# A change to a kernel

A Trainium2 kernel in raw Bass. Each change is traced through the code before it is run; then its result is given, and at the end why.

## The inputs

From the reference program:

~~~python
D_MODEL = 1024
BATCH = 1
SEQ = 256
DEPTH = 2
N_MIXERS = 4
RMS_EPS = 1e-6
D_FF = ((8 * D_MODEL // 3 + 255) // 256) * 256
DA_HEAD_DIM = 64
DA_HEADS = D_MODEL // (2 * DA_HEAD_DIM)
DA_QBLOCK = 128
RT_HEADS = 4
RT_KEY_DIM = D_MODEL // RT_HEADS
RT_VAL_DIM = 2 * RT_KEY_DIM
RT_CHUNK = 128
SG_WIDTH = 3 * D_MODEL
SG_GROUPS = 8
SG_CHUNK = 128
LRU_WIDTH = ((4 * D_MODEL // 3 + 255) // 256) * 256
LRU_BLOCK = 128
LRU_BLOCKS = LRU_WIDTH // LRU_BLOCK
CONV_WIDTH = 4
RG_C = 8.0
DEPTH_2 = 1
CHUNK = 64
N_PAST_CHUNKS = 8
BAND = (N_PAST_CHUNKS + 1) * CHUNK
ATT_HEADS = 8
ATT_HEAD_DIM = 64
ATT_WIDTH = ATT_HEADS * ATT_HEAD_DIM
MAX_REL = 256
N_REL = 2 * MAX_REL + 1
DN_HEADS = 4
DN_HEAD_DIM = 128
DN_WIDTH = DN_HEADS * DN_HEAD_DIM
CONV_K = 4
D_FF_2 = 4 * D_MODEL
EPS = 1e-6
SPLITS = [ATT_WIDTH, 2 * ATT_WIDTH, 3 * ATT_WIDTH,
          3 * ATT_WIDTH + 3 * DN_WIDTH,
          3 * ATT_WIDTH + 4 * DN_WIDTH,
          3 * ATT_WIDTH + 4 * DN_WIDTH + DN_HEADS]
def setup_inputs(seed=0):
    out = dict(first_inputs(seed))
    for name, value in second_inputs(seed + 1).items():
        if name != "x":
            out[name + "_2"] = value
    return out
def setup_inputs(seed=0):
    import zlib
    import numpy as np
    out = dict(_drawn_inputs(seed))
    spreads = {}
    factors = {'ffn1_norm': 2.981,
     'ffn2_norm': 4.856,
     'da_q_gain': 2.907,
     'da_k_gain': 2.851,
     'da_subln': 3.195,
     'rt_subln': 32.218,
     'att_q_gain_2': 3.797,
     'att_k_gain_2': 3.771,
     'att_out_gain_2': 21.867,
     'dn_out_gain_2': 32.512,
     'rel_bias_2': 7.787,
     'dn_a_log_2': 5.125,
     'ffn_norm_gain_2': 8.0}
    for name, (base, spread) in spreads.items():
        noise = np.random.default_rng([zlib.crc32(name.encode()), seed]).standard_normal(out[name].shape)
        drawn = base * np.exp(spread * noise) if base else spread * noise
        out[name] = __import__('jax').numpy.asarray(drawn.astype(out[name].dtype))
    for name, factor in factors.items():
        out[name] = (out[name] * factor).astype(out[name].dtype)
    return out
~~~

## The kernel

This version passes the check below. Parts that the changes do not touch are left out, as marked.

~~~python
from contextlib import ExitStack
import numpy as np
import concourse.bass as bass
from concourse import mybir
ALU = mybir.AluOpType
ACT = mybir.ActivationFunctionType
AX_X = mybir.AxisListType.X
F32 = mybir.dt.float32
F32R = mybir.dt.float32r
P = 128
T = 256
D = 1024
KD = D // P
EPS = 1e-6
RING = 3
BLOCK = 2048
FF = 2816
FFC = FF // 256
# ... lines 19 to 22 left out
CHUNK = 64
# ... lines 24 to 26 left out
LEVELS = 6
MASKED = -1e30
C_IDENT = 0
C_CUM = C_IDENT + P
C_LAST = C_CUM + P
C_OWN_IDENT = C_LAST + P
C_OWN_CUM = C_OWN_IDENT + CHUNK
C_LEVEL = C_OWN_CUM + CHUNK
C_END = C_LEVEL + LEVELS * CHUNK
def constants():
    j = np.arange(P)[:, None]
# ... lines 38 to 45 stand in the diff
    for n in range(LEVELS):
        half = 1 << n
        table[:, C_LEVEL + n * CHUNK:C_LEVEL + (n + 1) * CHUNK] = (
# ... lines 49 to 53 left out
    decay = np.where(dist[:, None, :] >= 0, gamma[None, :, None] ** np.maximum(dist, 0)[:, None, :], 0.0)
# ... lines 55 to 59 left out
def first_then_second_block(nc, A, out):
    ctx = ExitStack()
    with ctx:
        def sb(name, shape, dt=F32):
            return ctx.enter_context(nc.sbuf_tensor(name, shape, dt))
        def sem(name):
            return ctx.enter_context(nc.semaphore(name))
# ... lines 67 to 70 left out
        xg = sb("xg", [P, 2, D])
# ... lines 72 to 74 left out
        with nc.sbuf_tensor("relu", [P, 2, 512], F32) as relu:
# ... lines 76 to 78 left out
        square = hid[:, :, :].rearrange("p t n -> p (t n)")
# ... lines 80 to 83 left out
        table = sb("table", [P, C_END])
        room = sb("room", [P, 2 * 6144])
        rstd_row = room[:, 2 * 6144 - T:2 * 6144]
        qT = sb("qT", [P, 8, T])
        kT = sb("kT", [P, 8, T])
        bias = sb("bias", [P, 8, T])
# ... lines 90 to 113 left out
        da_proj, at = carve(0, 2, 3072)
        prob, at = carve(at, 2, 2, 384)
        prob1, at = carve(at, 384)
        mixed, at = carve(at, 2, 384)
        mixT, at = carve(at, 384)
        head_out, at = carve(at, 2, P)
        da_lam, at = carve(at, 4, DA_DH)
        lam_prod, at = carve(at, 2, DA_DH)
        subln, at = carve(at, P)
        rt_q, at = carve(0, 2, D)
        rt_k, at = carve(at, 2, D)
        rt_v, at = carve(at, 2, RT_H * RT_DV)
        rt_g, at = carve(at, 2, RT_H * RT_DV)
# ... lines 127 to 136 left out
        mx_dn, at = carve(0, 3, 2, 512)
        mx_gate, at = carve(at, 2, 512)
        mx_att, at = carve(at, 3, 2, 512)
        free = at
        conv_in, at = carve(at, 12, CONV_K - 1 + T)
        conv_v, at = carve(at, 4, T)
        conv_out = [qT[:, 4:8, :], kT[:, 4:8, :], conv_v]
        dn_qhT, dn_khT = qT[:, 4:8, :], kT[:, 4:8, :]
        prob_a = [carve(at, 384)[0], carve(at + 384, 384)[0], carve(free + 1536, 384)[0]]
# ... lines 146 to 148 left out
        def by_pair(ap):
            return ap.rearrange("p (u n) -> p u n", u=8)
        def flat(ap):
            return ap.rearrange("p a b -> p (a b)")
# ... lines 153 to 171 stand in the diff
        dn_gain = late[:, 640:768]
        gain_rows = late[0:64, 0:P]
        conv_w = sb("conv_w", [P, CONV_K * 12])
        a_log = sb("a_log", [P, DN_H])
        dt_bias = sb("dt_bias", [P, DN_H])
        att_gain = sb("att_gain", [P, 2])
        tail_w = sb("tail_w", [P, KD, 8])
# ... lines 179 to 185 stand in the diff
        ea = sb("ea", [P, DN_H])
        att_max = sb("att_max", [P, 8, 2])
        att_sum = sb("att_sum", [P, 2, 8])
        att_recip = sb("att_recip", [P, 2, 8])
        bank = [ctx.enter_context(nc.psum_tensor(f"bank{i}", [P, 512], F32)) for i in range(8)]
        ident = table[:, C_IDENT:C_IDENT + P]
# ... lines 192 to 269 left out
        mx_exprow = sem("mx_exprow")
# ... lines 271 to 275 left out
        mx_zero = sem("mx_zero")
# ... lines 277 to 284 left out
        mx_ktail = sem("mx_ktail")
        mx_back_psum = sem("mx_back_psum")
        mx_back = sem("mx_back")
        mx_gram = sem("mx_gram")
        mx_attT = sem("mx_attT")
# ... lines 290 to 292 left out
        mx_MT = sem("mx_MT")
        mx_Y = sem("mx_Y")
        mx_Ysb = sem("mx_Ysb")
        mx_Z = sem("mx_Z")
        mx_inv = sem("mx_inv")
# ... lines 298 to 303 stand in the diff
        mx_O = sem("mx_O")
        mx_SU = sem("mx_SU")
        mx_state = sem("mx_state")
# ... lines 307 to 366 left out
        def quarter(ap, b):
            return ap[:, 4 * b:4 * b + 4, :]
        def wide(ap):
            return ap.unsqueeze(2).to_broadcast([P, ap.shape[1], P])
# ... lines 371 to 374 left out
        def _(sp):
            def claim(n, turns):
                sp.wait_ge(lo_ready, n + 1 + RING * turns)
            def load_in_pair(n, w, j, c, turns=0):
                claim(n, turns)
                rows = w.rearrange("(j k p) n -> j p k n", k=4, p=P)[j]
                dst = raw[:, n % RING, :].rearrange("p (k h n) -> p k h n", k=4, h=2)
# ... lines 382 to 384 left out
            def load_in(n, w, j, col, turns=0):
                claim(n, turns)
                rows = w.rearrange("(j k p) n -> j p k n", k=4, p=P)[j]
                dst = raw[:, n % RING, :].rearrange("p (k n) -> p k n", k=4)
# ... lines 389 to 396 left out
            def load_first_half(kh):
                rows = ffn_weights[0][0].rearrange("(j k p) n -> j p k n", k=4, p=P)[0]
                dst = raw[:, 0, :].rearrange("p (k h n) -> p k h n", k=4, h=2)
# ... lines 400 to 476 left out
        def _(act):
# ... lines 478 to 521 left out
            def ffn(f, n0):
                cb = FFC * f
                def silu(c, i=0, at=4):
                    for b in range(4):
# ... lines 526 to 533 left out
                        else:
                            dst = (relu, relu, hid)[b][:, 0, b % 2 * T:b % 2 * T + T]
# ... lines 536 to 594 left out
            def read_chunk(n0, m0, m, dst, func=ACT.Copy, pair=None):
                for t in range(2):
# ... lines 597 to 602 left out
                    src = bank[(m % 3 if pair is None else pair) * 2 + t]
                    act.activation(dst[:, t, :], src[:, :], func, scale=rstd[:, t:t + 1])\
                        .then_inc(proj_read, 1)
            def da():
                n0, n1 = first["da_in"], first["da_out"]
                def read(m):
                    read_chunk(n0, 0, m, da_proj[:, :, da_cols[m]:da_cols[m] + 512], pair=da_pair[m])
# ... lines 610 to 615 left out
                def turned_q(c):
                    act.wait_ge(qk_turned, 2 * c + 1)
                    act.activation(qT[:, 2 * c:2 * c + 2, :].rearrange("p h n -> p (h n)"), bank[(6, 0, 0, 2)[c]][:, :], ACT.Copy,
                                   scale=da_gain[:, 0:1]).then_inc(qT_ready, 1)
                def exponentials(i, m):
# ... lines 621 to 623 left out
                    for b in range(2):
                        cols = slice(0, P) if b == 0 else slice(P, 384)
                        act.activation(prob[:, i % 2, m, cols], bank[6 + m][:, cols], ACT.Exp,
                                       bias=neg_max[:, i % 2, 2 * m + b:2 * m + b + 1],
# ... lines 628 to 698 left out
            def rt():
                n0, n1 = first["rt_in"], first["rt_out"]
                def turned_y(h):
                    dst, _, at = rt_yT[h]
# ... lines 703 to 739 left out
            def mix():
# ... lines 741 to 753 left out
                def silu(s):
                    act.wait_ge(mx_conv, 12 * s + 12)
                    act.activation(flat(conv_out[s]), flat(conv_out[s]), ACT.Silu).then_inc(mx_silu, 1)
# ... lines 757 to 761 left out
                def squares(s):
# ... lines 763 to 765 left out
                    act.activation(flat(sq8), flat(dn_tok[s]), ACT.Square).then_inc(mx_dnsq, 1)
                def probabilities(i):
                    act.wait_ge(mx_max, 2 * i + 2)
                    for b in range(2):
                        cols = slice(0, P) if b == 0 else slice(P, 384)
                        act.activation(prob_a[i % 3][:, cols], prob_a[i % 3][:, cols], ACT.Exp, scale=-1.0,
                                       bias=att_max[:, i, b:b + 1], accum_out=att_sum[:, b, i:i + 1])\
                                           .then_inc(mx_P, 1)
                def turned_probabilities(h):
# ... lines 775 to 777 left out
                    act.activation(probT, bank[2][:, 0:384], ACT.Copy).then_inc(mx_PT, 1)
# ... lines 779 to 793 left out
                dst = [mx_dn[:, m, :, :] for m in range(3)] + [mx_att[:, m, :, :] for m in range(3)] + [mx_gate]
                def read(m):
                    read_chunk(n0, 18, m, dst[m], ACT.Silu if m == 6 else ACT.Copy, mx_pair[m])
                for m in range(3):
# ... lines 798 to 800 left out
                    if m == 0:
                        act.wait_ge(mx_small, MX_SMALL)
                        act.activation(tail_hi[:, :, :], tail_w[:, :, :], ACT.Copy).then_inc(mx_tail_hi, 1)
                    read(m)
                act.wait_ge(mx_tail, 1)
                act.activation(tail_row, bank[6][0:8, 0:T], ACT.Copy).then_inc(mx_tail_sb, 1)
# ... lines 807 to 812 left out
                act.activation(conv_w[:, :], bank[7][:, 0:48], ACT.Copy).then_inc(mx_convw, 1)
                act.wait_ge(mx_zero, 1)
# ... lines 815 to 818 left out
                act.activation(ez, uu, ACT.Exp, scale=-1.0).then_inc(mx_exp, 1)
                act.activation(dd.rearrange("p (t h) -> p t h", t=2), tail_ab[:, :, 4:8], ACT.Exp, scale=-1.0)\
                    .then_inc(mx_exp, 1)
                act.activation(ea[:, :], a_log[:, :], ACT.Exp).then_inc(mx_exp, 1)
                act.wait_ge(mx_onep, 1)
                act.activation(ln, uu, ACT.Ln).then_inc(mx_ln, 1)
# ... lines 825 to 832 left out
                read(4)
# ... lines 834 to 836 left out
                act.wait_ge(mx_dec, 1)
                act.activation(edec, dec, ACT.Exp).then_inc(mx_etail, 1)
                act.wait_ge(mx_last_diff, 1)
# ... lines 840 to 851 stand in the diff
                squares(1)
                read(6)
                for c in range(2):
                    act.wait_ge(mx_aT_psum, 2 * c + 1)
                    act.activation(flat(qT[:, 2 * c:2 * c + 2, :]), bank[2 - 2 * c][:, :], ACT.Copy, scale=att_gain[:, 0:1])\
                        .then_inc(mx_aq, 1)
                for s in range(2):
                    for t in range(2):
                        act.wait_ge(mx_back_psum, 2 * s + t + 1)
                        act.activation((dn_qhT, dn_khT)[s][:, :, t * P:t * P + P], by_four(bank[4 + s * 2 + t][:, :]),
                                       ACT.Copy).then_inc(mx_back, 1)
                probabilities(0)
                turned_probabilities(0)
                probabilities(1)
                for n in range(1, LEVELS):
                    act.wait_ge(mx_Y, n)
# ... lines 868 to 893 stand in the diff
                split(n1 + 4)
                split(n1 + 5)
            act.sem_inc(proj_read, 6)
# ... lines 897 to 905 left out
            act.dma_start(table[:, P:], A["c_table"][:, P:]).then_inc(table_full, 16)
# ... lines 907 to 923 left out
        def _(pool):
# ... lines 925 to 939 left out
            def da():
# ... lines 941 to 947 left out
                pool.tensor_copy(diag_bias, bias[:, :, 0:P]).then_inc(bias_full, 1)
                pool.wait_ge(bias_full, 17)
                def q_squares(half):
# ... lines 951 to 953 left out
                    for t in range(2):
                        q = da_proj[:, t, half * 512:half * 512 + 512]
                        pool.tensor_tensor(xg[:, t, 0:512], q, q, ALU.mult).then_inc(qk_square, 1)
# ... lines 957 to 995 left out
            def mix():
# ... lines 997 to 1001 left out
                pool.memset(bias[0:CHUNK, :, 0:CHUNK], MASKED).then_inc(mx_bias, 1)
                pool.wait_ge(mx_bias, 17)
                def att_squares(s):
# ... lines 1005 to 1013 left out
                    pool.tensor_tensor(att_rs[:, at], att_ss[:, at], neghalf[:, 0:16], ALU.pow).then_inc(qk_rnorm, 1)
                att_squares(0)
                att_squares(1)
                for s in range(2):
                    pool.wait_ge(mx_dnss, s + 1)
                    link(pool.tensor_scalar(dn_ss[:, s, :], dn_ss[:, s, :], EPS, None, ALU.add))
                    ins = pool.tensor_tensor(dn_rstd[:, s, :], dn_ss[:, s, :], neghalf[:, 0:8], ALU.pow)
                    if s == 0:
                        link(ins)
# ... lines 1023 to 1035 stand in the diff
                pool.wait_ge(mx_MT, 4)
                for t in range(2):
                    pool.tensor_tensor(by_four(mx_gate[:, t, :]), by_four(mx_gate[:, t, :]),
                                       dn_gain[:, :].unsqueeze(1).to_broadcast([P, 4, P]), ALU.mult)\
                                           .then_inc(mx_gate_gain, 1)
                pool.wait_ge(mx_aoss, 2)
                link(pool.tensor_scalar(meansq[:, :], head_ss[:, :], 1.0 / 512, EPS, ALU.mult, ALU.add))
# ... lines 1043 to 1045 left out
                pool.tensor_tensor(dn_rstd[:, 0, :], dn_ss[:, 0, :], neghalf[:, 0:8], ALU.pow).then_inc(mx_or, 1)
# ... lines 1047 to 1056 left out
        def _(dve):
# ... lines 1058 to 1066 left out
            def split(n, turns=0):
                dve.wait_ge(hi_ready, n + 1 + RING * turns)
                dve.tensor_tensor(w_lo[:, n % RING, :], raw[:, n % RING, :], w_hi[:, n % RING, :].bitcast(F32),
                                  ALU.subtract).then_inc(lo_ready, 1)
# ... lines 1071 to 1114 left out
            def norm(g, scale=None, n=None):
                def lo(half):
                    for k in range(4 * half, 4 * half + 4):
                        dve.wait_ge(xt_hi_ready, 8 * g + k + 1)
                        dve.scalar_tensor_tensor(xT_lo[:, k, :], turned_x(k), gain_of(g, k), xT_hi[:, k, :].bitcast(F32),
                                                 ALU.mult, ALU.subtract).then_inc(xt_lo_ready, 1)
# ... lines 1121 to 1150 left out
            def ffn(f, n0):
# ... lines 1152 to 1183 left out
                last = FFC - 2
# ... lines 1185 to 1190 left out
            def da():
# ... lines 1192 to 1210 left out
                def mix_maps(h):
# ... lines 1212 to 1216 left out
                    for b in range(2):
                        cols = slice(0, P) if b == 0 else slice(P, 384)
                        last = dve.tensor_scalar(prob1[:, cols], prob[:, h % 2, 1, cols], recip_lam[:, b:b + 1],
# ... lines 1220 to 1238 left out
                def maxima(i):
                    for m in range(2):
                        dve.wait_ge(scores_ready, 2 * i + m + 1)
                        if i >= 2 and m == 0:
                            dve.wait_ge(da_exp, 4 * (i - 1))
                        for b in range(2):
                            cols = slice(0, P) if b == 0 else slice(P, 384)
                            dve.tensor_reduce(neg_max[:, i % 2, 2 * m + b:2 * m + b + 1], bank[6 + m][:, cols],
                                              AX_X, ALU.max, negate=True).then_inc(da_max, 1)
# ... lines 1248 to 1352 left out
            def mix():
# ... lines 1354 to 1356 left out
                def log_decay():
                    dve.wait_ge(mx_exp, 3)
                    dve.tensor_scalar(uu, ez, 1.0, None, ALU.add).then_inc(mx_onep, 1)
                    link(dve.tensor_scalar(beta, dd, 1.0, None, ALU.add))
                    dve.reciprocal(beta, beta).then_inc(mx_beta, 1)
# ... lines 1362 to 1375 left out
                def convolve(s):
                    dve.wait_ge(mx_conv_in, s + 1)
                    dve.wait_ge(mx_conv_in2, s + 1)
                    for j in range(1, CONV_K):
                        for k in range(4):
# ... lines 1381 to 1385 left out
                            dst = conv_out[s][:, k, :]
                            dve.scalar_tensor_tensor(dst, conv_in[:, c, j:j + T], conv_w[:, 12 * j + c:12 * j + c + 1],
                                                     dst, ALU.mult, ALU.add).then_inc(mx_conv, 1)
                def att_sum_squares(u):
                    dve.wait_ge(qk_square, 8 + u + 1)
                    dve.tensor_reduce(att_ss[:, 8 * u:8 * u + 8], att_square.rearrange("p (g d) -> p g d", d=AT_DH),
                                      AX_X, ALU.add).then_inc(qk_sumsq, 1)
# ... lines 1393 to 1399 left out
                def sum_squares(s):
                    dve.wait_ge(mx_dnsq, s + 1)
                    dve.tensor_reduce(dn_ss[:, s, :], sq8, AX_X, ALU.add).then_inc(mx_dnss, 1)
                def level_mask(n):
                    if n > 2:
                        dve.wait_ge(mx_Y, n - 2)
                    dve.tensor_tensor(dn_MT[n % 2], dn_AT, level[n], ALU.mult).then_inc(mx_MT, 1)
                def maxima(i):
                    dve.wait_ge(mx_S, i + 1)
                    if i >= 3:
                        dve.wait_ge(mx_PT_psum, i - 2)
                    for b in range(2):
                        cols, first_key = ((slice(0, P), P - 1), (slice(P, 384), T - 1))[b]
                        biased_maximum(prob_a[i % 3][:, cols], bank[i % 2][:, cols], bias[:, i, first_key::-1],
                                       att_max[:, i, b:b + 1]).then_inc(mx_max, 1)
                def att_out(g):
# ... lines 1416 to 1418 left out
                    for t in range(2):
                        dve.tensor_tensor(att_y[:, t, g * 256:g * 256 + 256].rearrange("p (g d) -> p g d", d=AT_DH),
# ... lines 1421 to 1452 stand in the diff
                    split(n0 + 2 + u)
                    if u == 1:
                        dve.wait_ge(mx_tail_hi, 1)
                        dve.tensor_tensor(tail_lo[:, :, :], tail_w[:, :, :], tail_hi[:, :, :].bitcast(F32), ALU.subtract)\
                            .then_inc(mx_tail_lo, 1)
                dve.wait_ge(mx_ab, 2)
                link(dve.tensor_tensor(by_t(zz), tail_ab[:, :, 0:4], each_t(dt_bias[:, :]), ALU.add))
                dve.scalar_tensor_tensor(uu, zz, -1.0, zz, ALU.mult, ALU.max).then_inc(mx_abs, 1)
# ... lines 1461 to 1470 left out
                dve.tensor_copy(dec, bank[6][:, 16:24]).then_inc(mx_dec, 1)
                convolve(1)
# ... lines 1473 to 1478 stand in the diff
                    for r in halves:
                        last = dve.tensor_tensor(quarter(dn_LT, b)[r], by_four(bank[4 + b][:, :])[r, :, r],
                                                 dec[r, 4 * b:4 * b + 4].unsqueeze(2).to_broadcast([CHUNK, 4, CHUNK]),
                                                 ALU.subtract)
                link(last)
                dve.tensor_scalar(flat(dn_LT), flat(dn_LT), 0.0, None, ALU.min).then_inc(mx_diff, 1)
# ... lines 1485 to 1488 left out
                dve.wait_ge(mx_etail, 2)
                link(dve.tensor_tensor(bed, beta, edec, ALU.mult))
# ... lines 1491 to 1497 stand in the diff
                dve.tensor_tensor(flat(dn_AT), flat(dn_LT), bank[2][:, :], ALU.mult).then_inc(mx_masked, 1)
                sum_squares(0)
                att_normalise(0)
                att_normalise(1)
                for t in range(2):
                    dve.wait_ge(mx_tok_psum, 4 + t + 1)
                    dve.tensor_tensor(quarter(dn_vbeta, t), by_four(bank[4 + t][:, :]), wide(beta[:, 4 * t:4 * t + 4]), ALU.mult)\
                        .then_inc(mx_vbeta, 1)
                sum_squares(1)
                for s in range(2):
                    dve.wait_ge(mx_dnr, s + 1)
                    dve.wait_ge(mx_tok, 4)
                    dve.tensor_tensor(dn_tok[s], dn_tok[s], wide(dn_rstd[:, s, :]), ALU.mult).then_inc(mx_dnn, 1)
# ... lines 1511 to 1517 left out
                dve.wait_ge(mx_gram, 1)
                link(dve.tensor_tensor(flat(dn_AT), flat(dn_AT), bank[4][:, :], ALU.mult))
                dve.tensor_tensor(dn_X, dn_AT, level[0], ALU.mult).then_inc(mx_N0, 1)
                dve.wait_ge(mx_N0, 1)
                link(dve.tensor_tensor(dn_XT, own_idents, dn_X, ALU.subtract))
                level_mask(1)
                dve.wait_ge(mx_N0T, 1)
# ... lines 1525 to 1531 stand in the diff
                    if n == 4:
# ... lines 1533 to 1566 stand in the diff
                        at = (slice(None), slice(4 * p, 4 * p + 4), slice(t * P, t * P + P))
                        dve.tensor_tensor(xT_lo[at], by_four(bank[b + t][:, :]), xT_hi[at].bitcast(F32), ALU.subtract)\
                            .then_inc(yT_lo, 1)
                turned_output(0, 0)
                for t in range(2):
                    dve.wait_ge(mx_osq, t + 1)
                    dve.tensor_reduce(dn_ss[:, 0, 4 * t:4 * t + 4], by_four(square[:, t * 512:t * 512 + 512]), AX_X,
                                      ALU.add).then_inc(mx_oss, 1)
# ... lines 1575 to 1601 left out
        def _(pe):
# ... lines 1603 to 1619 left out
            def in_block(n, j, banks, turns=0, norm=None, done=None):
                wait_block(n, turns)
                hi, lo = by_four(w_hi[:, n % RING, :]), by_four(w_lo[:, n % RING, :])
                for t in range(2):
                    if norm is not None and j == 0 and t == 1:
                        turn(norm, 1)
                    tok = slice(t * P, t * P + P)
# ... lines 1627 to 1634 left out
            def out_block(n, lhs, k0, start, stop, turns=0, norm=None, accs=range(4)):
# ... lines 1636 to 1638 left out
                for q in accs:
                    if q == 3 and norm is not None:
                        turn(norm, 0)
                    tok = slice(q % 2 * P, q % 2 * P + P)
# ... lines 1643 to 1766 left out
            def da():
                n0 = first["da_in"]
                both = ident_r.unsqueeze(1).to_broadcast([P, 2, P])
                def out_part(h, q):
# ... lines 1771 to 1778 left out
                    tok = slice(q % 2 * P, q % 2 * P + P)
# ... lines 1780 to 1785 left out
                def half_block(u, t):
# ... lines 1787 to 1795 left out
                    tok = slice(t * P, t * P + P)
# ... lines 1797 to 1966 left out
            def mix():
# ... lines 1968 to 2000 left out
                def to_tokens(s):
                    pe.wait_ge(mx_silu, s + 1)
                    for t in range(2):
                        for h in range(4):
                            tr = pe.transpose(bank[4 + s % 2 * 2 + t][:, h * P:h * P + P],
                                              conv_out[s][:, h, t * P:t * P + P], ident)
                        tr.then_inc(mx_tok_psum, 1)
# ... lines 2008 to 2031 left out
                def values_2(h):
# ... lines 2033 to 2035 left out
                    v = mx_att[:, 2, :, h * AT_DH:h * AT_DH + AT_DH]
                    o = [bank[3][:, h % 4 * P + t * AT_DH:h % 4 * P + (t + 1) * AT_DH] for t in range(2)]
# ... lines 2038 to 2074 stand in the diff
                            tr = pe.transpose(bank[b + t][:, k * P:k * P + P], src[:, t, k * P:k * P + P], ident)
                        tr.then_inc(yT_psum, 1)
                for m in range(7):
                    for j in range(2):
# ... lines 2079 to 2095 left out
                        elif m == 4:
                            pe.wait_ge(mx_g, 1)
                            pe.wait_ge(table_full, 32)
                            pe.matmul(bank[6][:, 16:24], cum, gg, start=True, stop=True).then_inc(mx_cum, 1)
                        elif m == 5 and j == 0:
                            pe.wait_ge(mx_dec, 1)
                            pe.matmul(bank[6][:, 24:32], last_row, dec, start=True, stop=True).then_inc(mx_last, 1)
                            pe.wait_ge(mx_conv_in, 3)
# ... lines 2104 to 2115 stand in the diff
                            to_tokens(2)
                        if j == 0 and m > 3:
                            pe.wait_ge(proj_read, 6 + 2 * (18 + m))
# ... lines 2119 to 2136 left out
                for b, rhs in ((4, dn_khT), (7, dn_qhT)):
                    for u in range(8):
                        for r in halves:
                            tok = slice(u // 4 * P + r.start, u // 4 * P + r.stop)
                            mm = pe.matmul(bank[b][r, u * CHUNK:u * CHUNK + CHUNK], dn_khT[:, u % 4, tok],
                                           rhs[:, u % 4, tok], start=True, stop=True)
                    mm.then_inc(mx_gram, 1)
# ... lines 2144 to 2150 left out
                for n in range(1, LEVELS):
                    pe.wait_ge(mx_MT, n)
                    if n == 1:
                        pe.wait_ge(mx_inv0, 1)
                    else:
                        pe.wait_ge(mx_inv, 2 * n - 3)
                    by_chunk(bank[4], dn_MT[n % 2], dn_X).then_inc(mx_Y, 1)
# ... lines 2158 to 2194 stand in the diff
                pe.wait_ge(mx_y, 4)
                turn_output(1, dn_y, 6)
                out_block(n1 + 1, (xT_hi, xT_lo), 2, False, False, accs=(1, 2, 3))
# ... lines 2198 to 2239 left out
~~~

## The check

Each version is built for the chip and then run in the instruction-level simulator with its race detector on. The run must end, and the outputs must be finite and agree with the reference within bounds. A version can fail by a data race, a semaphore race, a deadlock, NaN or inf, wrong values, a read of memory that it has not written, or a refusal by the build. The simulator fills memory that was never written with NaN and refuses most reads of bytes that still belong to an earlier tile. The race detector takes semaphore waits and drains, with what follows from them, as order. Queue order serves between TensorE's matmuls and transposes, except in the row-tile case below; on another engine it does not order a compute instruction's write after an earlier compute instruction's read, whatever the distance. It also counts as data races, when nothing orders them, two engines on one PSUM bank and 32-partition quadrant, reads included; two matmuls from different row tiles of one tiling mode into one bank and quadrant; and two Pool instructions in which different Q7 cores both read or both write the same 16 partitions, the cores being counted from each operand's start partition. A wait on an engine's compute instruction covers its earlier compute instructions. Most reads of SBUF or PSUM bytes last written under another tensor's name are refused, padding included.

## Change 1, to the kernel above

~~~diff
--- before.py
+++ after.py
@@ -38,8 +38,8 @@
     i = np.arange(P)[None, :]
     table = np.zeros((P, C_END), np.float32)
     table[:, C_IDENT:C_IDENT + P] = i == j
-    table[:, C_CUM:C_CUM + P] = (j <= i) & (j // CHUNK == i // CHUNK)
-    table[:, C_LAST:C_LAST + P] = j == (i // CHUNK) * CHUNK + CHUNK - 1
+    table[:, C_CUM:C_CUM + P] = j <= i
+    table[:, C_LAST:C_LAST + P] = j == P - 1
     jc, ic = j % CHUNK, i[:, :CHUNK]
     table[:, C_OWN_IDENT:C_OWN_IDENT + CHUNK] = ic == jc
     table[:, C_OWN_CUM:C_OWN_CUM + CHUNK] = jc <= ic
@@ -153,19 +153,24 @@
         dn_tok = [by_pair(room[:, s * 1024:s * 1024 + 1024]) for s in range(3)]
         dn_kbe, dn_ktail, dn_vbeta = dn_tok
         dn_AT = by_pair(room[:, free:free + 512])
-        dn_attT = by_pair(room[:, free + 1024:free + 1536])
+        dn_attT = by_pair(room[:, 5120:6144])
         dn_X = by_pair(room[:, free + 2048:free + 2560])
         dn_XT = by_pair(flat(conv_v)[:, 0:512])
         dn_LT = by_pair(xg[:, 0, 0:512])
         dn_exprow = by_pair(xg[:, 1, :])
-        dn_Y = by_pair(flat(dn_khT)[:, 0:512])
-        dn_val = by_pair(room[:, free:free + 1024])
-        dn_kcT = [by_pair(room[:, free + 2048 + c * 512:free + 2560 + c * 512]) for c in range(2)]
-        dn_state, dn_vnew = [xg[:, 0, 0:512], flat(kT[:, 4:6, :])], xg[:, 0, 512:1024]
+        dn_Y = by_pair(room[:, free + 512:free + 1024])
+        halves = [slice(0, CHUNK), slice(CHUNK, P)]
+        first_half, second_half = halves
+        dn_cross_LT = by_pair(xg[first_half, 0, 512:1024])
+        dn_cross_AT = by_pair(flat(conv_v)[first_half, 512:1024])
+        dn_XT_whole = by_pair(flat(dn_khT))
+        dn_val = room[:, free:free + 512]
+        dn_kcT = room[:, free + 2560:free + 3072].rearrange("p (h n) -> p h n", h=4)
+        dn_state = xg[:, 0, 0:512]
+        dn_vnew = [xg[:, 0, 512:1024], room[:, free + 2048:free + 2560]]
         dn_y = room[:, 0:1024].rearrange("p (t n) -> p t n", t=2)
         sq8 = by_pair(square)
         dn_MT = [by_pair(square[:, 0:512]), by_pair(square[:, 512:1024])]
-        halves = [slice(0, CHUNK), slice(CHUNK, P)]
         att_y = mx_att[:, 0, :, :]
         out_gain = late[:, 0:512]
         conv_row = late[0:CONV_K * 12, 512:640]
@@ -179,7 +184,7 @@
         tail_hi = sb("tail_hi", [P, KD, 8], F32R)
         tail_lo = sb("tail_lo", [P, KD, 8], F32R)
         small = sb("small", [P, 24, 8])
-        (ab, zz, ez, uu, ln, dd, gg, beta, dec, etail, edec, bed, dn_ss, dn_rstd, att_ss, att_rs) = (
+        (neg_dec, zz, ez, uu, ln, dd, gg, beta, dec, etail, edec, bed, dn_ss, dn_rstd, att_ss, att_rs) = (
             [small[:, n, :] for n in range(12)] + [small[:, n:n + 2, :] for n in (12, 14)]
             + [small[:, n:n + 4, :].rearrange("p a b -> p (a b)") for n in (16, 20)])
         tail_ab = sb("tail_ab", [P, 2, 8])
@@ -298,6 +303,11 @@
         mx_val = sem("mx_val")
         mx_valsb = sem("mx_valsb")
         mx_kc = sem("mx_kc")
+        mx_cross_LT = sem("mx_cross_LT")
+        mx_cross_AT = sem("mx_cross_AT")
+        mx_cross_att = sem("mx_cross_att")
+        mx_cross_Y = sem("mx_cross_Y")
+        mx_cross_X = sem("mx_cross_X")
         mx_qd = sem("mx_qd")
         mx_KS = sem("mx_KS")
         mx_vnew = sem("mx_vnew")
@@ -840,12 +850,16 @@
                 act.activation(etail, etail, ACT.Exp).then_inc(mx_etail, 1)
                 act.wait_ge(mx_rows, 1)
                 act.wait_ge(mx_diff, 1)
-                for b in range(2):
-                    act.activation(flat(quarter(dn_exprow, b)), bank[4 + b][:, :], ACT.Exp).then_inc(mx_exprow, 1)
+                act.activation(flat(quarter(dn_exprow, 1)), bank[5][:, :], ACT.Exp).then_inc(mx_exprow, 1)
                 act.activation(flat(dn_LT), flat(dn_LT), ACT.Exp).then_inc(mx_exprow, 1)
                 split(n0 + 13)
+                for u in range(8):
+                    at = u % 4 * P + CHUNK
+                    cross = act.activation(dn_cross_LT[:, u, :], bank[4 + u // 4][first_half, at:at + CHUNK], ACT.Exp,
+                                           bias=neg_dec[first_half, u:u + 1])
+                cross.then_inc(mx_cross_LT, 1)
+                read(5)
                 tokens(0)
-                read(5)
                 silu(2)
                 squares(0)
                 tokens(1)
@@ -868,26 +882,27 @@
                     act.activation(flat(dn_Y), bank[4][:, :], ACT.Copy).then_inc(mx_Ysb, 1)
                     if n <= 3:
                         split(n1 + n - 1)
+                    if n + 1 == LEVELS:
+                        probabilities(6)
                     turned_probabilities(n)
-                    probabilities(n + 1)
-                probabilities(7)
-                act.wait_ge(mx_val, 1)
-                for b in (1, 0):
-                    if b == 0:
-                        act.wait_ge(mx_vnew, 1)
-                    act.activation(flat(quarter(dn_val, b)), bank[4 + b][:, :], ACT.Copy).then_inc(mx_valsb, 1)
+                    probabilities(n + 1 if n + 1 < LEVELS else 7)
                 turned_probabilities(6)
+                act.wait_ge(mx_Z, 2 * LEVELS - 1)
+                act.activation(dn_XT_whole[first_half, :, second_half], by_pair(bank[5][first_half, :]), ACT.Copy,
+                               scale=-1.0).then_inc(mx_cross_X, 1)
                 turned_probabilities(7)
+                act.wait_ge(mx_val, 2)
+                act.activation(dn_val, bank[5][:, :], ACT.Copy).then_inc(mx_valsb, 1)
                 act.wait_ge(mx_ao, 4)
                 for t in range(2):
                     act.activation(relu[:, 0, :], att_y[:, t, :], ACT.Square, accum_out=head_ss[:, t:t + 1])\
                         .then_inc(mx_aoss, 1)
                     act.wait_ge(mx_aoss, t + 1)
-                act.wait_ge(mx_O, 2)
+                act.wait_ge(mx_O, 1)
                 act.wait_ge(mx_dnss, 2)
                 act.activation(square[:, 0:512], bank[4][:, :], ACT.Square).then_inc(mx_osq, 1)
                 turned_output(0, 0)
-                act.wait_ge(mx_O, 4)
+                act.wait_ge(mx_O, 2)
                 act.activation(square[:, 512:1024], bank[5][:, :], ACT.Square).then_inc(mx_osq, 1)
                 turned_output(1, 6)
                 split(n1 + 3)
@@ -1023,13 +1038,16 @@
                         ins = pool.tensor_scalar(dn_rstd[:, 0, :], dn_rstd[:, 0, :], DN_D ** -0.5, None, ALU.mult)
                     ins.then_inc(mx_dnr, 1)
                 pool.wait_ge(mx_back_psum, 4)
-                pool.tensor_tensor(dn_kbe, dn_tok[1], wide(bed), ALU.mult).then_inc(mx_ktail, 1)
-                pool.wait_ge(mx_ktail, 1)
-                pool.tensor_tensor(dn_ktail, dn_tok[1], wide(etail), ALU.mult).then_inc(mx_ktail, 1)
-                pool.wait_ge(mx_MT, 2)
-                pool.tensor_tensor(dn_qhT[:, :, 0:P], dn_qhT[:, :, 0:P], quarter(dn_exprow, 0), ALU.mult)\
+                pool.tensor_tensor(quarter(dn_kbe, 1), quarter(dn_tok[1], 1), wide(bed[:, 4:8]), ALU.mult)\
                     .then_inc(mx_ktail, 1)
-                pool.wait_ge(mx_MT, 3)
+                pool.tensor_tensor(quarter(dn_ktail, 0), quarter(dn_tok[1], 0), wide(etail[:, 0:4]), ALU.mult)\
+                    .then_inc(mx_ktail, 1)
+                pool.wait_ge(mx_ktail, 2)
+                pool.memset(dn_attT[second_half, :, first_half], 0.0).then_inc(mx_zero, 1)
+                pool.wait_ge(mx_zero, 2)
+                pool.wait_ge(mx_gram, 4)
+                pool.memset(dn_XT_whole[second_half, :, first_half], 0.0).then_inc(mx_zero, 1)
+                pool.wait_ge(mx_zero, 3)
                 pool.tensor_tensor(dn_qhT[:, :, P:T], dn_qhT[:, :, P:T], quarter(dn_exprow, 1), ALU.mult)\
                     .then_inc(mx_qd, 1)
                 pool.wait_ge(proj_read, 6 + 2 * 25)
@@ -1421,32 +1439,6 @@
                                           bank[3][:, :].rearrange("p (h t d) -> p t h d", h=4, t=2)[:, t],
                                           att_recip[:, t, 4 * g:4 * g + 4].unsqueeze(2).to_broadcast([P, 4, AT_DH]),
                                           ALU.mult).then_inc(mx_ao, 1)
-                def new_values(n):
-                    t, r = n // 2, slice(n % 2 * CHUNK, n % 2 * CHUNK + CHUNK)
-                    if n == 0:
-                        dve.wait_ge(mx_val, 1)
-                        dve.tensor_copy(dn_vnew[r, :], bank[4][r, :]).then_inc(mx_vnew, 1)
-                    else:
-                        if n == 1:
-                            dve.wait_ge(mx_valsb, 2)
-                        dve.wait_ge(mx_KS, n)
-                        if n >= 2:
-                            dve.wait_ge(mx_O, n - 1)
-                        dve.tensor_tensor(dn_vnew[r, :], flat(quarter(dn_val, t))[r, :], bank[6][r, :], ALU.subtract)\
-                            .then_inc(mx_vnew, 1)
-                def new_state(n):
-                    t, last = n // 2, n % 2 * CHUNK + CHUNK - 1
-                    dve.wait_ge(mx_SU, n + 1)
-                    if n == 0:
-                        dve.tensor_copy(dn_state[0], bank[7][:, :]).then_inc(mx_state, 1)
-                    else:
-                        dve.wait_ge(mx_O, n)
-                        for h in range(4):
-                            at = slice(h * P, h * P + P)
-                            dve.wait_ge(mx_state, 4 * (n - 1) + 1)
-                            decay = dn_exprow[:, 4 * t + h, last:last + 1]
-                            dve.scalar_tensor_tensor(dn_state[n % 2][:, at], dn_state[(n - 1) % 2][:, at], decay, bank[7][:, at],
-                                                     ALU.mult, ALU.add).then_inc(mx_state, 1)
                 norm(6, None, n0 + 1)
                 dve.memset(conv_in[:, :, 0:3], 0.0).then_inc(mx_zero, 1)
                 for u in range(6):
@@ -1473,6 +1465,7 @@
                 att_sum_squares(0)
                 dve.wait_ge(mx_dec, 1)
                 dve.wait_ge(mx_last, 1)
+                dve.tensor_scalar(neg_dec, dec, -1.0, None, ALU.mult)
                 dve.tensor_tensor(etail, bank[6][:, 24:32], dec, ALU.subtract).then_inc(mx_last_diff, 1)
                 dve.wait_ge(mx_rows, 1)
                 for b in range(2):
@@ -1491,7 +1484,7 @@
                 att_sum_squares(2)
                 att_sum_squares(3)
                 dve.wait_ge(table_full, 32)
-                dve.wait_ge(mx_exprow, 3)
+                dve.wait_ge(mx_exprow, 2)
                 link(dve.tensor_tensor(dn_LT, dn_LT, sum_mask, ALU.mult))
                 dve.wait_ge(mx_rows, 2)
                 dve.wait_ge(mx_conv, 36)
@@ -1525,7 +1518,9 @@
                 dve.tensor_tensor(dn_X, own_idents, by_pair(bank[5][:, :]), ALU.subtract).then_inc(mx_inv0, 1)
                 maxima(1)
                 dve.wait_ge(mx_gram, 2)
-                dve.tensor_tensor(flat(dn_attT), flat(dn_LT), bank[7][:, :], ALU.mult).then_inc(mx_attT, 1)
+                for r in halves:
+                    own = dve.tensor_tensor(dn_attT[r, :, r], dn_LT[r], by_pair(bank[7][r, :]), ALU.mult)
+                own.then_inc(mx_attT, 1)
                 for n in range(1, LEVELS):
                     if n + 1 < LEVELS:
                         level_mask(n + 1)
@@ -1533,34 +1528,52 @@
                         att_out(0)
                     elif n > 1:
                         split(n1 + min(n - 2, 2))
-                    for z, (dst, src) in enumerate(((dn_X, bank[5]), (dn_XT, bank[6]))):
-                        if z or n + 1 < LEVELS:
-                            dve.wait_ge(mx_Z, min(2 * n - 1 + z, 2 * LEVELS - 3))
+                    if n + 1 < LEVELS:
+                        for z, (dst, src) in enumerate(((dn_X, bank[5]), (dn_XT, bank[6]))):
+                            dve.wait_ge(mx_Z, 2 * n - 1 + z)
                             if n > 1:
                                 dve.wait_ge(mx_inv, 2 * n - 3 + z)
                             dve.tensor_tensor(flat(dst), flat(dst), src[:, :], ALU.subtract).then_inc(mx_inv, 1)
-                        elif n + 1 == LEVELS:
-                            maxima(6)
-                            maxima(7)
-                    if n + 1 < LEVELS:
+                        if n == 1:
+                            dve.wait_ge(mx_gram, 3)
+                            dve.wait_ge(mx_cross_LT, 1)
+                            dve.tensor_tensor(dn_cross_AT, dn_cross_LT, by_pair(bank[7][first_half, :]), ALU.mult)\
+                                .then_inc(mx_cross_AT, 1)
                         maxima(n + 1)
-                new_values(0)
-                dve.wait_ge(mx_val, 2)
-                dve.wait_ge(mx_inv, 2 * LEVELS - 3)
-                for b in (1, 0):
-                    dve.tensor_copy(flat(dn_kcT[b]), bank[6 + b][:, :]).then_inc(mx_kc, 1)
-                new_state(0)
+                    else:
+                        maxima(6)
+                        maxima(7)
+                        dve.wait_ge(mx_Z, 2 * n - 1)
+                        dve.wait_ge(mx_inv, 2 * n - 3)
+                        dve.tensor_tensor(dn_X[first_half], dn_X[first_half], by_pair(bank[5][first_half, :]), ALU.subtract)\
+                            .then_inc(mx_inv, 1)
+                        dve.wait_ge(mx_Z, 2 * n)
+                        dve.wait_ge(mx_inv, 2 * n - 2)
+                        for r in halves:
+                            own = dve.tensor_tensor(dn_XT_whole[r, :, r], dn_XT[r], by_pair(bank[6][r, :]), ALU.subtract)
+                        own.then_inc(mx_inv, 1)
+                dve.wait_ge(mx_Y, LEVELS)
+                dve.tensor_tensor(dn_Y[second_half], by_pair(bank[4][second_half, :]),
+                                  beta[second_half, :].unsqueeze(2).to_broadcast([CHUNK, 8, CHUNK]), ALU.mult)\
+                    .then_inc(mx_cross_Y, 1)
+                dve.wait_ge(mx_gram, 4)
+                dve.tensor_tensor(dn_attT[first_half, :, second_half], dn_cross_LT, by_pair(bank[7][first_half, :]), ALU.mult)\
+                    .then_inc(mx_cross_att, 1)
+                dve.wait_ge(mx_val, 1)
+                dve.tensor_copy(dn_vnew[0], bank[4][:, :]).then_inc(mx_vnew, 1)
                 att_out(1)
-                new_values(1)
-                new_state(1)
-                new_values(2)
+                dve.wait_ge(mx_val, 3)
+                dve.tensor_copy(flat(dn_kcT), bank[6][:, :]).then_inc(mx_kc, 1)
+                dve.wait_ge(mx_SU, 1)
+                dve.tensor_copy(dn_state, bank[7][:, :]).then_inc(mx_state, 1)
+                dve.wait_ge(mx_KS, 1)
+                dve.wait_ge(mx_valsb, 1)
+                dve.tensor_tensor(dn_vnew[1], dn_val, bank[6][:, :], ALU.subtract).then_inc(mx_vnew, 1)
                 dve.wait_ge(mx_aor, 1)
                 dve.wait_ge(mx_ao, 4)
                 for t in range(2):
                     dve.scalar_tensor_tensor(att_y[:, t, :], att_y[:, t, :], head_rstd[:, t:t + 1], out_gain[:, :],
                                              ALU.mult, ALU.mult).then_inc(mx_ay, 1)
-                new_state(2)
-                new_values(3)
                 def turned_output(p, b):
                     for t in range(2):
                         dve.wait_ge(yT_hi, 8 + 2 * p + t + 1)
@@ -2038,37 +2051,18 @@
                     pe.matmul(o[0], probT[:, 0:P], v[:, 0, :], start=True, stop=True)
                     pe.matmul(o[1], probT[:, P:T], v[:, 0, :], start=True, stop=False)
                     pe.matmul(o[1], probT[:, T:384], v[:, 1, :], start=False, stop=True).then_inc(mx_AV, 1)
-                def recur(n):
-                    t, r = n // 2, slice(n % 2 * CHUNK, n % 2 * CHUNK + CHUNK)
-                    tok = slice(t * P + r.start, t * P + r.stop)
-                    if n:
-                        if n == 1:
-                            pe.wait_ge(mx_kc, 2)
-                            pe.wait_ge(mx_qd, 1)
-                        pe.wait_ge(mx_state, 4 * (n - 1) + 1)
-                        for h in range(4):
-                            mm = pe.matmul(bank[6][r, h * P:h * P + P], dn_kcT[n % 2][:, 4 * t + h, :],
-                                           dn_state[(n - 1) % 2][:, h * P:h * P + P], start=True, stop=True)
-                        mm.then_inc(mx_KS, 1)
-                        for h in range(4):
-                            at = slice(h * P, h * P + P)
-                            pe.matmul(bank[4 + t][r, at], dn_qhT[:, h, tok], dn_state[(n - 1) % 2][:, at],
-                                      start=h == 0, stop=False)
-                    else:
-                        pe.wait_ge(mx_kc, 1)
-                    pe.wait_ge(mx_vnew, n + 1)
-                    if n < 3:
-                        for h in range(4):
-                            mm = pe.matmul(bank[7][:, h * P:h * P + P], dn_ktail[r, 4 * t + h, :],
-                                           dn_vnew[r, h * P:h * P + P], start=True, stop=True)
-                        mm.then_inc(mx_SU, 1)
-                    if n == 0:
-                        pe.wait_ge(mx_valsb, 2)
+                def cross_gram(rhs):
+                    for u in range(8):
+                        tok = [slice(u // 4 * P + r.start, u // 4 * P + r.stop) for r in halves]
+                        mm = pe.matmul(bank[7][first_half, u * CHUNK:u * CHUNK + CHUNK], dn_khT[:, u % 4, tok[0]],
+                                       rhs[:, u % 4, tok[1]], start=True, stop=True)
+                    mm.then_inc(mx_gram, 1)
+                def by_head(dst, lhsT, rhs, start=True, stop=True):
                     for h in range(4):
                         at = slice(h * P, h * P + P)
-                        mm = pe.matmul(bank[4 + t][r, at], dn_attT[r, 4 * t + h, :], dn_vnew[r, at],
-                                       start=n == 0, stop=n == 0 or h == 3)
-                    mm.then_inc(mx_O, 1)
+                        mm = pe.matmul(dst[:, at], lhsT[:, h, :], rhs[:, at], start=start and (stop or h == 0),
+                                       stop=stop and (start or h == 3))
+                    return mm
                 def turn_output(p, src, b):
                     for t in range(2):
                         for k in range(4):
@@ -2104,12 +2098,12 @@
                             pe.wait_ge(mx_conv_in2, 3)
                             rows(dec, 4)
                             own_rows(beta, 2)
-                        elif m == 5:
-                            pe.wait_ge(mx_exprow, 2)
-                            to_tokens(0)
                         elif m == 6 and j == 0:
                             pe.wait_ge(mx_last_diff, 1)
                             pe.wait_ge(mx_convw, 1)
+                            pe.wait_ge(mx_exprow, 1)
+                            pe.wait_ge(mx_cross_LT, 1)
+                            to_tokens(0)
                             to_tokens(1)
                         elif m == 6:
                             pe.wait_ge(mx_tok, 2)
@@ -2158,37 +2152,63 @@
                     values_2(n - 1)
                     if n % 2:
                         pair_scores((n + 1) // 2)
+                    if n == 1:
+                        pe.wait_ge(mx_attT, 1)
+                        cross_gram(dn_khT)
+                    elif n == 2:
+                        pe.wait_ge(mx_cross_AT, 1)
+                        cross_gram(dn_qhT)
                     pe.wait_ge(mx_Ysb, n)
                     if n > 1:
                         pe.wait_ge(mx_inv, 2 * n - 2)
                     if n + 1 < LEVELS:
                         by_chunk(bank[5], dn_XT, dn_Y).then_inc(mx_Z, 1)
+                    else:
+                        for u in range(8):
+                            mm = pe.matmul(bank[5][first_half, u * CHUNK:u * CHUNK + CHUNK], dn_XT[first_half, u, :],
+                                           dn_Y[first_half, u, :], start=True, stop=True)
+                        mm.then_inc(mx_Z, 1)
                     by_chunk(bank[6], dn_Y, dn_XT).then_inc(mx_Z, 1)
                     values(n)
                 pe.wait_ge(mx_inv, 2 * LEVELS - 3)
-                pe.wait_ge(mx_ktail, 2)
-                pe.wait_ge(mx_attT, 1)
                 for u in range(8):
-                    for r in halves:
-                        mm = pe.matmul(bank[4 + u // 4][r, u % 4 * P:u % 4 * P + P], dn_XT[r, u, :], dn_vbeta[r, u, :],
-                                  start=True, stop=True)
-                mm.then_inc(mx_val, 1)
+                    mm = pe.matmul(bank[4][second_half, u * CHUNK:u * CHUNK + CHUNK], dn_cross_AT[:, u, :],
+                                   dn_X[first_half, u, :], start=True, stop=True)
+                mm.then_inc(mx_Y, 1)
                 values_2(5)
                 values(6)
+                pe.wait_ge(mx_cross_Y, 1)
+                pe.wait_ge(mx_inv, 2 * LEVELS - 2)
                 for u in range(8):
-                    for c, r in enumerate(halves):
-                        mm = pe.matmul(bank[6 + c][:, u * CHUNK:u * CHUNK + CHUNK], dn_kbe[r, u, :], dn_XT[r, u, :],
-                                       start=True, stop=True)
-                mm.then_inc(mx_val, 1)
+                    mm = pe.matmul(bank[5][first_half, u * CHUNK:u * CHUNK + CHUNK], dn_Y[second_half, u, :],
+                                   dn_XT_whole[second_half, u, second_half], start=True, stop=True)
+                mm.then_inc(mx_Z, 1)
                 values_2(6)
                 values(7)
-                recur(0)
+                pe.wait_ge(mx_zero, 3)
+                pe.wait_ge(mx_cross_X, 1)
+                for t in range(2):
+                    by_head(bank[4 + t], quarter(dn_XT_whole, t), flat(quarter(dn_vbeta, t))).then_inc(mx_val, 1)
                 values_2(7)
-                recur(1)
-                recur(2)
+                pe.wait_ge(mx_ktail, 2)
+                for h in range(4):
+                    mm = pe.matmul(bank[6][:, h * P:h * P + P], dn_kbe[:, 4 + h, :], dn_XT_whole[:, 4 + h, :],
+                                   start=True, stop=True)
+                mm.then_inc(mx_val, 1)
+                pe.wait_ge(mx_cross_att, 1)
+                pe.wait_ge(mx_vnew, 1)
+                by_head(bank[7], quarter(dn_ktail, 0), dn_vnew[0]).then_inc(mx_SU, 1)
+                by_head(bank[4], quarter(dn_attT, 0), dn_vnew[0]).then_inc(mx_O, 1)
+                pe.wait_ge(mx_kc, 1)
+                pe.wait_ge(mx_state, 1)
+                by_head(bank[6], dn_kcT, dn_state).then_inc(mx_KS, 1)
+                pe.wait_ge(mx_qd, 1)
+                pe.wait_ge(mx_valsb, 1)
+                by_head(bank[5], dn_qhT[:, :, P:T], dn_state, stop=False)
+                pe.wait_ge(mx_vnew, 2)
+                by_head(bank[5], quarter(dn_attT, 1), dn_vnew[1], start=False).then_inc(mx_O, 1)
                 pe.wait_ge(mx_ay, 2)
                 turn_output(0, att_y, 0)
-                recur(3)
                 pe.wait_ge(yT_lo, 8 + 2)
                 out_block(n1, (xT_hi, xT_lo), 0, True, False)
                 out_block(n1 + 1, (xT_hi, xT_lo), 2, False, False, accs=(0,))
~~~

### Trace

1. Hunks in order.
- Table: `C_CUM` becomes `j <= i` and `C_LAST` `j == P - 1`, so the chunk spans 128 tokens.
- Aliases: `dn_attT` to `room[5120:6144]`, `dn_Y` to `free+512`, `dn_XT_whole` over `dn_khT`, `dn_val` at `free`, `dn_kcT` at `free+2560`, `dn_vnew` in `xg` and `free+2048`, new `dn_cross_LT`, `dn_cross_AT`.
- `ab` renamed `neg_dec`; five new semaphores.
- ACT: one `exprow` exp on bank 5, eight cross exps on banks 4 and 5, `read(5)` before `tokens(0)`.
- ACT loop and tail: `probabilities` reordered, cross copy from bank 5, `mx_val`, `mx_O` counts.
- - Pool: half-sized `kbe`/`ktail`, two memsets on `mx_zero`.
- DVE: `new_values`/`new_state` removed, `neg_dec` write, `mx_exprow` 2, new inverse tail.
- PE: `recur` removed, `cross_gram`, `by_head`, `to_tokens(0)` moved, new tail on banks 4 to 7.

2. Is `neg_dec` written before ACT reads it? The DVE write has no increment, but the next DVE line increments `mx_last_diff`, and ACT has `act.wait_ge(mx_last_diff, 1)` earlier. A wait covers the earlier DVE instruction. `dec` is covered by `dve.wait_ge(mx_dec, 1)`. Closed.

3. Do the cross exps collide on banks 4 and 5? PE writes them in `rows(dec, 4)`; DVE reads them for `dn_LT` and increments `mx_diff`; ACT waits `mx_rows` 1 and `mx_diff` 1. PE next writes them in `to_tokens(0)`, behind `pe.wait_ge(mx_cross_LT, 1)`. Ordered on both sides. `read(5)` needs block m = 5, which PE finishes before m = 6, so no cycle forms.

4. Can a cross exp overflow? The argument is dec[column token] minus dec[partition token]. For u = 0, `at` = 64: columns 64..127 against partitions 0..63. With `j <= i`, dec is a running sum over 128 tokens of log decays, negative by construction, so later minus earlier is at most 0. Finite.

5. Counts. `mx_exprow`: ACT increments twice; PE waits 1, DVE waits 2. `mx_Z`: n = 1..4 give 8, n = 5 gives 9 and 10, the cross product 11; DVE waits 9, 10, ACT waits `2 * LEVELS - 1` = 11. `mx_inv`: 8, then 9, 10; PE waits 9, 10. `mx_Y`: 5 plus one, DVE waits 6. `mx_val`: 1, 2, 3. `mx_gram`: 2 plus n = 1 and n = 2. Each has one incrementing engine. `mx_zero`: DVE gives 1; Pool's 2 and 3 follow `mx_back_psum` 4, which depends on ACT lines past `act.wait_ge(mx_zero, 1)`. No ambiguity.

6. Addresses. `free` = 3072 + 1024 + 3072 = 7168. `mx_att[:, m]` holds 1024 columns each from 4096, so `room[5120:6144]` is the attention key slice. `dn_AT` 7168.., `dn_Y` 7680..8192, `prob_a[2]` 8704..9088, `dn_X` 9216..9728, `dn_kcT` 9728..10240; `conv_in` ends at 10276 and is dead by then. Is the key slice free at the memset? Pool waits `mx_back_psum` 4; ACT waits `mx_aT_psum` before `mx_back_psum`, which suggests PE transposes the keys first, but those PE lines are left out.

7. Bank 7 in the loop. DVE reads it for `own` (`mx_attT`); PE waits that before `cross_gram(dn_khT)`. DVE reads at n = 1 behind `mx_gram` 3 and increments `mx_cross_AT`; PE waits that at n = 2. The fourth gram stays until DVE reads it after the loop, and `by_head(bank[7], ...)` waits `mx_cross_att`. `values` banks are left out; ACT copies `probT` from bank 2 and `values_2` uses bank 3.

8. Is `dn_khT` dead when it becomes `dn_XT_whole`? Its last printed reader is `cross_gram(dn_qhT)`. Pool's memset waits `mx_gram` 4; DVE's write waits `mx_Z` 10; ACT's waits 11. The four quadrants are written by DVE (two), Pool and ACT; PE waits `mx_inv` 10, `mx_zero` 3, `mx_cross_X` 1 before reading the whole. Pool's scaling of `dn_qhT` also follows `mx_gram` 4, and `mx_zero` 3 separates it from the memset. Covered.

9. Cross products. Bank 4 second half is written after `mx_Ysb` 5 and `mx_inv` 9. DVE overwrites `dn_Y[second_half]` after `mx_Y` 6, covering `by_chunk(bank[6], dn_Y, ...)` and, through PE, ACT's copy. PE then writes `bank[5][first_half]` from row tile 64..127; the earlier write there came from rows 0..63. Between them: DVE read it (`mx_inv` 9), and PE waited. For bank 4 partitions 64..127, the earlier `by_chunk` write is covered by `mx_Ysb` 5. The Trainium skill, PSUM — Partial Sum Buffer, demands synchronisation across row tiles, and both places have it.

10. Tail banks. `by_head` into bank 4 follows `mx_cross_Y`, bank 5 follows `mx_cross_X`. Bank 6 write for `kcT` follows `mx_inv` 10; KS write follows `mx_kc`. Bank 4 output follows `mx_vnew` 1; bank 5 follows `mx_valsb` 1. With `stop=False`, only h = 0 has start; the bits clear for the bank, h = 1..3 overwrite, and the second `by_head` accumulates. No other start hits bank 5 between. `turn_output(1, dn_y, 6)` waits `mx_y` 4.

11. SBUF reuse in the tail. `dn_vnew[0]` overlays `dn_cross_LT`, read by DVE for `mx_cross_att` just before, on the same engine, which the detector does not order. The write waits `mx_val` 1; PE issues that after `mx_cross_X`, and ACT's cross copy follows `turned_probabilities(6)` and `mx_Z` 11, which follows `mx_cross_Y`. That increment precedes the `mx_cross_att` instruction. So the chain stops one instruction short.

12. Is there another path? DVE order: `mx_cross_Y` op, `wait mx_gram 4`, the read of `dn_cross_LT` (`xg[0:64, 0, 512:1024]`), `wait mx_val 1`, `tensor_copy(dn_vnew[0], ...)` writing `xg[:, 0, 512:1024]`. The only printed wait on `mx_cross_att` is `pe.wait_ge(mx_cross_att, 1)`, which stands after all three `mx_val` increments. PE's waits before `mx_val` 1 are `mx_cross_Y`, `mx_inv` 10, `mx_zero` 3, `mx_cross_X`, and those inside `values(7)` and `values_2(6)`, left out. Those lead through ACT to `mx_max`, whose last increments, `maxima(7)`, precede the read; `att_out(0)` is at n = 4 and `att_out(1)` comes after the copy. No DVE increment at or after the read is waited on before the copy. The write after read on partitions 0..63 has queue order only.

13. Remaining reuse. `dn_state` over `dn_LT`: last read is `own`, covered through `mx_attT` and `mx_SU`. `dn_vnew[1]` over `dn_X`: covered by `mx_KS`. `dn_val` over `dn_AT`: `level_mask(5)` is covered through `mx_MT` and `mx_val`. `dn_cross_AT` over `conv_v`: read by `to_tokens(2)`, before `mx_gram` 3. DVE operands start on matching partitions with one PSUM input each. The algebra, XT12 = -(X22 A21 X11)ᵀ form with beta on second-half rows, is consistent with the own blocks.

14. Weighing. Counts, banks and row tiles close; the memset on the key slice rests on unseen lines. The unordered same-engine overwrite of `dn_cross_LT` by `dn_vnew[0]` in step 12 holds on every schedule and comes before any output is compared. The forecast is a data race on `xg[0:64, 0, 512:1024]`.

Verdict before the run: it fails with a data race (chance of passing: 10 in 100).

### Result

The version failed with a data race.

~~~text
RaceCondition: Single-core race (core 0)
WRITE(xg) without proper synchronization with prior op READ(xg) which is DVE instruction #929, but this WRITE is only synchronized with DVE instructions through #928.
Prior Instruction I-3877 : DVE TensorTensor wait:S[mx_gram]>=4 out=[dt.float32@room_set+5184:[[12288, 64], [128, 8], [1, 64]]] in=[dt.float32@xg_set+512:[[2048, 64], [1, 512]], dt.float32@bank7_set:[[512, 64], [1, 512]]] op=AluOpType.mult  update:S[mx_cross_att]++1
Current Instruction I-3879 : DVE TensorCopy wait:S[mx_val]>=1 out=[dt.float32@xg_set+512:[[2048, 128], [1, 512]]] in=[dt.float32@bank4_set:[[512, 128], [1, 512]]]  update:S[mx_vnew]++1
~~~

## Trying a fix

Step 12 found this fault: DVE #929 (I-3877) reads xg+512, `dn_cross_LT`, and I-3879 overwrites it as `dn_vnew[0]`, ordered only through #928. A repair can wait for that read's own increment, `mx_cross_att`, on DVE before the copy.

~~~diff
--- before.py
+++ after.py
@@ -1561,4 +1561,5 @@
                     .then_inc(mx_cross_att, 1)
                 dve.wait_ge(mx_val, 1)
+                dve.wait_ge(mx_cross_att, 1)
                 dve.tensor_copy(dn_vnew[0], bank[4][:, :]).then_inc(mx_vnew, 1)
                 att_out(1)
~~~

The product that reads `dn_cross_LT` increments `mx_cross_att` to 1, its only increment, so the copy now starts after that read. The product stands earlier in the DVE stream and needs only `mx_gram` 4, which PE reaches inside the loop, so the wait adds no cycle. No address or count changes. The other printed aliases close through PE waits. The remaining risk is a second race or a wrong value behind left-out lines. Chance of passing: 84 in 100.

The patched version passed the check.

The run confirms that the version passes with one added wait; it was not run on a chip. The wait cures the race, since the copy now starts after the product has finished reading. It gives up only the overlap of those two DVE instructions, and all of the change stays. The forecast's "The other printed aliases close through PE waits" rests partly on left-out lines, such as those that last read the key slice.

## Why change 1 failed

The check sets the rule that decides the case: on DVE, queue order does not order a write after an earlier read. A semaphore wait or a drain has to cover the read; a wait that reaches only the operation before it does not.

The original kernel kept `dn_vnew` at this address, where no `dn_cross_LT` existed.

Harm on a chip is unsettled (not run). The Trainium skill, VectorE: DVE Perf Modes, reports stale same-engine reads after writes, which is the opposite order.

The trace in hindsight. Steps 11 and 12 decided the case, and they hold. The sums 7168 and 10276 and the counts `mx_Z` 11, `mx_inv` 10 and `mx_val` 3 recount.

Some steps rested on left-out lines or assertion: step 4 (sign of the decays), step 6 (key slice free at the memset), steps 7 and 12 (`values` banks and waits) and the algebra in step 13. The message shows that the unseen waits did not cover the read. The patched version keeps the other lines and passes, so the remaining doubts close for the simulator. The trace named no second fault, and the run of the patched version showed none.

To carry over. When a change lays a new alias over a buffer that one non-TensorE engine reads and later rewrites, with no drain between, follow the rewrite's waits, and those that stand before it, back to the last instruction of that engine they cover. Check that this instruction is at or after the read.
